# A change to a kernel

A Trainium2 kernel in raw Bass. Each change is traced through the code before it is run; then its result is given, and at the end why.

## The inputs

From the reference program:

~~~python
D_MODEL = 2048
BATCH = 1
SEQ = 256
DEPTH = 1
DEC_BATCH = 8
DEC_SEQ = 8
PAST_LEN = 256
PAGE_SIZE = 128
F32 = jnp.float32
N_META = 16
RMS_EPS = 1e-6
M_H = 4
M_DK = 128
M_DV = 256
M_CHUNK = 64
F_BIAS_INIT = 3.0
A_H = 8
A_DH = 128
IDX_H = 16
IDX_D = 64
TOPK_MAX = 256
Q_BLOCK = 128
REL_BUCKETS = 32
REL_MAX_DIST = 128
PEER_H = 8
PEER_DQ = 256
N_KEYS = 128
N_EXPERTS = N_KEYS * N_KEYS
PEER_TOPK = 16
PEER_BLOCK = 128
IN_SPLITS = (M_H * M_DK, M_H * M_DK, M_H * M_DV, M_H * M_DV, M_H, M_H,
             A_H * A_DH, A_H * A_DH, A_H * A_DH, IDX_H * IDX_D, IDX_D, IDX_H)
P_IN = sum(IN_SPLITS)
MIX = M_H * M_DV + A_H * A_DH
kernel_name = 'mlstm_dsa_peer_hybrid_step'
_drawn_inputs = setup_inputs
def setup_inputs(seed: int = 0) -> dict:
    key = jax.random.key(seed)
    ks = jax.random.split(key, 24)
    n_pages = PAST_LEN // PAGE_SIZE
    n_used = DEC_BATCH * n_pages
    n_pool = n_used + max(1, n_used // 4)
    def nrm(k, shape, s):
        return jax.random.normal(k, shape, F32) * s
    page_table = jax.random.permutation(ks[8], n_pool)[:n_used].reshape(DEC_BATCH, n_pages).astype(jnp.int32)
    return {
        'x_prompt': nrm(ks[0], (BATCH, SEQ, D_MODEL), 1.0),
        'x_sample': nrm(ks[1], (DEC_BATCH, DEC_SEQ, D_MODEL), 1.0),
        'cache_k': nrm(ks[2], (DEPTH, n_pool, PAGE_SIZE, A_H, A_DH), 1.0),
        'cache_v': nrm(ks[3], (DEPTH, n_pool, PAGE_SIZE, A_H, A_DH), 1.0),
        'cache_kidx': nrm(ks[4], (DEPTH, n_pool, PAGE_SIZE, IDX_D), 1.0),
        'state_C': nrm(ks[5], (DEPTH, DEC_BATCH, M_H, M_DK, M_DV), 0.1),
        'state_n': nrm(ks[6], (DEPTH, DEC_BATCH, M_H, M_DK), 0.1),
        'state_m': nrm(ks[7], (DEPTH, DEC_BATCH, M_H), 1.0),
        'page_table': page_table,
        'meta_tokens': nrm(ks[9], (N_META, D_MODEL), 1.0),
        'rel_bias': nrm(ks[10], (REL_BUCKETS, A_H), 0.5),
        'final_norm_g': 1.0 + nrm(ks[11], (D_MODEL,), 0.02),
        'norm1_g': 1.0 + nrm(ks[12], (DEPTH, D_MODEL), 0.02),
        'w_in': nrm(ks[13], (DEPTH, D_MODEL, P_IN), D_MODEL ** -0.5),
        'b_i': nrm(ks[14], (DEPTH, M_H), 0.1),
        'b_f': F_BIAS_INIT + nrm(ks[15], (DEPTH, M_H), 0.1),
        'mh_norm_g': 1.0 + nrm(ks[16], (DEPTH, M_H * M_DV), 0.02),
        'w_out': nrm(ks[17], (DEPTH, MIX, D_MODEL), MIX ** -0.5),
        'norm2_g': 1.0 + nrm(ks[18], (DEPTH, D_MODEL), 0.02),
        'peer_wq': nrm(ks[19], (DEPTH, D_MODEL, PEER_H * PEER_DQ), D_MODEL ** -0.5),
        'peer_k1': nrm(ks[20], (DEPTH, PEER_H, N_KEYS, PEER_DQ // 2), (PEER_DQ // 2) ** -0.5),
        'peer_k2': nrm(ks[21], (DEPTH, PEER_H, N_KEYS, PEER_DQ // 2), (PEER_DQ // 2) ** -0.5),
        'peer_u': nrm(ks[22], (DEPTH, N_EXPERTS, D_MODEL), D_MODEL ** -0.5),
        'peer_v': nrm(ks[23], (DEPTH, N_EXPERTS, D_MODEL), PEER_H ** -0.5),
    }
def setup_inputs(seed=0):
    import zlib
    import numpy as np
    out = dict(_drawn_inputs(seed))
    spreads = {}
    factors = {'final_norm_g': 8.423, 'b_f': 8.0, 'mh_norm_g': 3.107, 'norm2_g': 3.274}
    for name, (base, spread) in spreads.items():
        noise = np.random.default_rng([zlib.crc32(name.encode()), seed]).standard_normal(out[name].shape)
        drawn = base * np.exp(spread * noise) if base else spread * noise
        out[name] = __import__('jax').numpy.asarray(drawn.astype(out[name].dtype))
    for name, factor in factors.items():
        out[name] = (out[name] * factor).astype(out[name].dtype)
    return out
~~~

## The kernel

This version passes the check below. Parts that the changes do not touch are left out, as marked.

~~~python
from contextlib import ExitStack
import numpy as np
import concourse.bass as bass
from concourse import mybir
ALU = mybir.AluOpType
ACT = mybir.ActivationFunctionType
F32 = mybir.dt.float32
I32 = mybir.dt.int32
U32 = mybir.dt.uint32
FR = mybir.dt.float32r
AX_X = mybir.AxisListType.X
P = 128
D = 2048
KC = D // P
META, SEQ, SB, ST = 16, 256, 8, 8
TP = META + SEQ
TS = SB * ST
T = TP + TS
N = SEQ + TS
MH, DK, DV = 4, 128, 256
AH, DH = 8, 128
IH, ID = 16, 64
TOPK_P = 64
PAST, PAGE = 256, 128
TOPK_S = (PAST + ST) // 4
KS = PAST + ST
QW = AH * ST // 2
QG = AH // 2 * (QW + ST)
NK = 128
PH, PK = 8, 16
BUCKETS = 32
EPS = 1e-6
NEG = -1.0e30
GONE = -3.0e38
C_MQ, C_MK, C_MV, C_MO = 0, 512, 1024, 2048
C_IG, C_FG = 3072, 3076
C_AQ, C_AK, C_AV, C_IQ, C_IK, C_IW = 3080, 4104, 5128, 6152, 7176, 7240
J_MQ, J_MK, J_MV, J_MO, J_AQ, J_AK, J_AV, J_IQ = 0, 4, 8, 16, 24, 32, 40, 48
NJ = 56
TILES = NJ + 2
SLOTS = [*range(J_IQ, J_IQ + 8)]
# ... lines 42 to 44 left out
HEAD_FIRST = 18
IX_FIRST = 34
NO_META = {*range(J_MQ, J_MQ + 4), *range(J_MO, J_MO + 8), *range(J_AQ, J_AQ + 8), *range(J_IQ, J_IQ + 8)}
NAT = [(0, 128), (128, 128), (256, 16), (TP, TS)]
XTILES = [(0, 128), (128, 128), (256, 80)]
NTILES = [(0, 128), (128, 128), (256, 64)]
BTW = 400
RW = 528
NG, ND, NW, NF, NH = 4, 4, 6, 6, 4
NQ = 3
HELD = (KC - 2, KC - 1)
RING = KC - len(HELD)
SEEN = (META + P, TP)
SINCE = (0, 112, 240)
SCORE_AT = (0, 256, 400, 416)
SAMPLE_ORDER = (0, 4, 1, 5, 2, 6, 3, 7)
SAMPLE_BANK = {0: 0, 1: 0, 4: 1, 5: 1, 2: 2, 3: 2, 6: 3, 7: 3}
HD = 1024
HSTEPS = 6
POINTS_B = 2 * KC + 3 + 4 + 2 * KC + 1 + 8
LD = 256
SMALL_LOADS = 11
SM_W = (128, 80)
SM = 208
def bucket_of(rel):
    rel = np.maximum(rel, 0)
    half = BUCKETS // 2
    nf = np.maximum(rel, 1).astype(np.float32)
    scale = np.float32(np.log(128 / half))
    large = half + (np.log(nf / np.float32(half)).astype(np.float32) / scale * np.float32(BUCKETS - half)).astype(np.int32)
    return np.where(rel < half, rel, np.minimum(large, BUCKETS - 1))
def constants():
# ... lines 77 to 80 left out
    out["iota"] = np.tile(np.arange(P), (P, 1))
# ... lines 82 to 92 left out
    out["same_t"] = (p % ST)[:, None] == np.tile(np.arange(ST), SB)[None]
# ... lines 94 to 99 left out
    at, packed, col = {}, [], 0
    for name, a in out.items():
        at[name] = (col, a.shape)
# ... lines 103 to 105 left out
def plan_jobs():
# ... lines 107 to 117 left out
    jobs = [("natki",)]
    jobs += [("nat", i, q) for i in range(4) for q in range(2, 6)]
    jobs += [("bs",)]
    jobs += [("nout",)]
# ... lines 122 to 151 left out
def build(nc, a, o, consts, const_at):
    JOB, HOME, TURN = plan_jobs()
    ctx = ExitStack()
    base = 16512
    def at(name, offset, shape, dt=F32):
        return nc.alloc_sbuf_tensor_at(name, shape, dt, offset=base + offset, align_bytes=4)
    def sem(name):
        return ctx.enter_context(nc.semaphore(name))
    UV_DR = a["peer_uv"]
    ROUNDS = [PH * PK, PH * PK, PH * PK // 2]
    FIRST = [0, PH * PK, 2 * PH * PK]
    TOTAL = sum(ROUNDS)
    COLS = [P, P, TS]
    def tile_of(r):
        t = 0 if r < FIRST[1] else 1 if r < FIRST[2] else 2
        return t, r - FIRST[t]
    APART = tuple(range(3, PH * PK - 4, 4))
    def sums_by(r):
        return r + 1 - sum(1 for n in APART if n <= r)
    def row_used(eng, r):
        if r in APART:
            eng.wait_ge(S["apart_done"], APART.index(r) + 1)
        else:
            eng.wait_ge(S["acc_done"], sums_by(r))
    def rounds_by(point):
        return min(point, POINTS_B) * 3 // 2 + max(0, point - POINTS_B)
    def full_read(eng, n):
        part, k = n // KC, n % KC
        if k == KC - 1:
            take(eng, (("wo", "wq")[part], 0, 3))
        else:
            eng.wait_ge(S["wk_used"], (KC - 1) * part + k + 1)
    def raw_row(n):
        return held[HELD.index(n)] if n in HELD else wf[n % NF]
    def ring_row(part, f, k):
        return RING * f + k if part == 2 else 2 * RING + KC * f + k
    def tail_sync(sp, out):
        def full_rows(w, part, rows_=range(KC)):
            for k in rows_:
                n = KC * part + k
                if n >= NF:
                    full_read(sp, n - NF)
                sp.dma_start(raw_row(n)[:], w[P * k:P * k + P, :]).then_inc(wf_in[n % NF], 16)
# ... lines 195 to 209 left out
        def broadcast(dst, src, done):
            sp.dma_start(dst[:], bass.AP(tensor=src.tensor, offset=src.offset, ap=[[0, P], [1, D]])).then_inc(S[done], 16)
# ... lines 212 to 265 left out
        def sample_turn():
            b = open_bank(("sT2",))
            evacuated(pe, ("sO",))
            for c in range(AH // 2):
                mm = flip(b[:, c * P:(c + 1) * P], outS[:, c * DH:(c + 1) * DH], P)
            close(mm)
        def query(t, q, what):
            b = open_bank((what, t, q))
            evacuated(pe, (("wq" if what == "qt" else "qt"), t, q))
            for n in range(4):
                part = slice((4 * q + n) * P, (4 * q + n + 1) * P)
                if what == "qt":
                    mm = flip(b[:, n * P:(n + 1) * P], qqn[t][:, part], P)
                else:
                    mm = pe.matmul(b[:, n * P:(n + 1) * P], x2T[t][:, 4 * q + n, :], kT12[:, 4 * q + n, :], start=True, stop=True)
            close(mm)
        def first_query(k):
            if k == KC - 4:
                query(0, 0, "qt")
            elif k == KC - 3:
                pe.wait_ge(S["keys_in"], 16)
                query(0, 0, "pS")
            elif k == KC - 2:
                query(0, 1, "qt")
# ... lines 290 to 295 left out
                def cell(k, d):
                    n = KC * part + k
                    pe.wait_ge(S["wk_lo"], n + 1)
                    cols = slice(512 * d, 512 * d + 512)
                    pe.matmul(outs[d][:], lh[:, k, :], wfh[n % NH][:, cols], start=(k == 0), stop=False)
                    pe.matmul(outs[d][:], ll[:, k, :], wfh[n % NH][:, cols], start=False, stop=False)
                    mm = pe.matmul(outs[d][:], lh[:, k, :], wfl[n % NF][:, cols], start=False, stop=(k == KC - 1))
                    if k == KC - 1:
                        close(mm)
                    elif d == 3:
                        mm.then_inc(S["wk_used"], 1)
# ... lines 307 to 375 left out
        def beside():
            point[0] += 1
            while done[0] < rounds_by(point[0]) - 1:
                add_rows(done[0])
                done[0] += 1
# ... lines 381 to 384 left out
    def weight_high(act, n):
        act.wait_ge(wf_in[n % NF], 16 * (n // NF + 1))
        if n >= NH:
            full_read(act, n - NH)
        nc.scalar.copy(wfh[n % NH][:], raw_row(n)[:]).then_inc(S["wk_hi"], 1)
    def weight_low(dve, n):
        dve.wait_ge(S["wk_hi"], n + 1)
        nc.vector.tensor_tensor(wfl[n % NF][:], raw_row(n)[:], wfh[n % NH][:].bitcast(F32), ALU.subtract).then_inc(S["wk_lo"], 1)
    def tail_scalar(act, link):
        def exp_gate(t, h):
            act.wait_ge(S["best_done"], PH * t + h + 1)
            nc.scalar.activation(gate[t][:, h, :], gate[t][:, h, :], ACT.Exp, accum_out=gsum[t][:, h:h + 1]).then_inc(S["gate_exp"], 1)
        def row_squares(t):
            w = COLS[t]
            row_used(act, FIRST[t] + ROUNDS[t] - 1)
            for d in range(4):
                ins = nc.scalar.activation(h1[t][0:w, 512 * d:512 * d + 512], accs[t][d][0:w, :], ACT.Square, accum_out=ssq[0:w, d:d + 1])
            ins.then_inc(S["sums_sq"], 1)
        def row_root(t):
            w = COLS[t]
            act.wait_ge(S["sums_ms"], t + 1)
            nc.scalar.activation(ssq[0:w, 0:1], ssq[0:w, 0:1], ACT.Sqrt).then_inc(S["sums_rms"], 1)
# ... lines 407 to 429 left out
        def evacuate(key, dst):
            b = take(act, key)
            give(nc.scalar.copy(dst, b[:] if len(dst.shape) == 2 else b[:].rearrange("p (n w) -> p n w", n=4)), key)
        def project(g, beside):
            tiles = ((0,), (1, 2))[g]
            def squares_of(t, d):
                evacuated(act, ("wo", t, d))
                part = slice(512 * d, 512 * d + 512)
                return nc.scalar.activation(x2n[t][:, part], h1[t][:, part], ACT.Square, accum_out=nst[t][:, d:d + 1])
# ... lines 439 to 465 left out
            for t in tiles:
                for q in range(4):
                    if g:
                        evacuate(("xt", t, q), x2T[t][:, 4 * q:4 * q + 4, :])
                    else:
                        b = take(act, ("xt", 0, q))
                        nc.scalar.copy(lh[:, 4 * q:4 * q + 4, :], b[:].rearrange("p (n w) -> p n w", n=4)).then_inc(S["lhs_hi"], 1)
                    if q % 2:
                        beside()
# ... lines 475 to 505 left out
        def beside():
            point[0] += 1
            while done[0] < min(rounds_by(point[0]), TOTAL):
                one_gelu(done[0])
                done[0] += 1
            if point[0] in gate_at:
                exp_gate(*gate_at[point[0]])
# ... lines 513 to 517 left out
        row_root(2)
    def tail_pool(pool):
        take(pool, ("wq", 0, 3))
        for t in range(3):
            if t == 2:
                pool.wait_ge(S["c_rows"], 1)
            ids = expert2 if t == 2 else expert[t]
            for j in range(ROUNDS[t]):
                r = FIRST[t] + j
                if t < 2 and j % PK == 0:
                    pool.wait_ge(S["e_done"], PH * t + j // PK + 1)
                if r >= NG:
                    row_used(pool, r - NG)
                nc.gpsimd.indirect_dma_start(out=rows_in[r % NG][:], out_offset=None, in_=UV_DR,
                                             in_offset=bass.IndirectOffsetOnAxis(ap=ids[:, j:j + 1], axis=0)).then_inc(row_in[r % NG], 16)
# ... lines 533 to 535 left out
        def top_pair(tops, places, src):
            link(nc.vector.max(tops[:, 0:8], src))
            link(nc.vector.max_index(places[:, 0:8], tops[:, 0:8], src))
        def next_pair(tops, places, src):
            link(nc.vector.match_replace(src, tops[:, 0:8], src, GONE))
            link(nc.vector.max(tops[:, 8:16], src))
            link(nc.vector.max_index(places[:, 8:16], tops[:, 8:16], src))
        def key_of(n):
            link(nc.vector.tensor_tensor(equal[:], rows3(placef[:, n, :]), cols3(iota[:, 0:PK]), ALU.is_equal))
            link(nc.vector.tensor_tensor(equal[:], equal[:], cols3(bestf[:, n, :]), ALU.mult))
            link(nc.vector.tensor_reduce(slot[:, n, :], equal[:], AX_X, ALU.add))
# ... lines 547 to 570 left out
        def halves():
            dve.wait_ge(S["e_done"], PH * 3)
            dve.wait_ge(S["gate_done"], PH * 3)
            flat = gate[2][:].rearrange("p h k -> p (h k)")
            for n in range(2):
                half = slice(TS * n, TS * n + TS)
                link(nc.vector.tensor_copy(gate2[half, :], flat[half, half]))
                ins = nc.vector.tensor_copy(expert2[half, :], expert[2][half, half])
            ins.then_inc(S["c_rows"], 1)
        def row_mean(t):
            w = COLS[t]
            dve.wait_ge(S["sums_sq"], t + 1)
            link(nc.vector.tensor_reduce(yst[0:w, 0:1], ssq[0:w, 0:4], AX_X, ALU.add))
            nc.vector.tensor_scalar(ssq[0:w, 0:1], yst[0:w, 0:1], 1.0 / D, EPS, ALU.mult, ALU.add).then_inc(S["sums_ms"], 1)
        def row_out(t):
            w = COLS[t]
            dve.wait_ge(S["sums_rms"], t + 1)
            link(nc.vector.reciprocal(yst[0:w, 1:2], ssq[0:w, 0:1]))
            dve.wait_ge(S["gf_in"], 16)
            for d in range(4):
                part = slice(512 * d, 512 * d + 512)
                ins = nc.vector.scalar_tensor_tensor(h1[t][0:w, part], accs[t][d][0:w, :], yst[0:w, 1:2], gf[0:w, part], ALU.mult, ALU.mult)
                if t == 2 or d == 3:
                    ins.then_inc(S["y_done"], 1)
        def one_dot(r):
            t, j = tile_of(r)
            dve.wait_ge(row_in[r % NG], 16 * (r // NG + 1))
            u = rows_in[r % NG][:, 0:D]
            nc.vector.tensor_tensor_reduce(u, u, x2n[t][:], 1.0, 0.0, ALU.mult, ALU.add, dots[t % 2][:, j:j + 1]).then_inc(S["dot_done"], 1)
        def apart(r):
            n = APART.index(r)
            dve.wait_ge(S["weight_done"], r + 1)
            if n:
                dve.wait_ge(S["apart_done"], n)
            nc.vector.scalar_tensor_tensor(h1[0][:], rows_in[r % NG][:, D:2 * D], dots[0][:, r:r + 1], h1[0][:], ALU.mult, ALU.add).then_inc(S["apart_done"], 1)
        def row_work(r):
            t, j = tile_of(r)
            if t and j == 1:
                row_mean(t - 1)
            if t and j == 2:
                row_out(t - 1)
        def project(g, beside):
            tiles = ((0,), (1, 2))[g]
            def add_input(t, d):
                part = slice(512 * d, 512 * d + 512)
                b = take(dve, ("wo", t, d))
                give(nc.vector.tensor_tensor(h1[t][:, part], h1[t][:, part], b[:], ALU.add), ("wo", t, d))
# ... lines 618 to 662 left out
        def samples_twice():
            evacuated(dve, ("sT2",))
            link(nc.vector.tensor_tensor(ident2[:], ident[:, 0:TS], ident[:, TS:P], ALU.add))
            for n in range(2):
                ins = nc.vector.tensor_copy(mix2[:, :, TS * n:TS * n + TS], mixC[:])
            ins.then_inc(S["mix_dup"], 1)
# ... lines 669 to 701 left out
    with ctx:
# ... lines 703 to 708 left out
        PR = 29696
        CH = T * 4
        projT = at("projT", PR, [P, NJ, T])
        xnat = at("xnat", PR, [P, 3, D])
        WR = PR + NJ * CH
        wring = [at(f"wring{s}", WR + s * 16384, [P, KC, LD]) for s in range(2)]
        mixA, mixB = [at(f"mix{n}", WR + 33024 + 8192 * n, [P, KC, P]) for n in range(2)]
        mixC = at("mixC", WR + 33024 + 16384, [P, KC, TS])
        mix = (mixA, mixB, mixC)
        NR = WR + 33024 + KC * CH
# ... lines 719 to 722 left out
        xnh = at("xnh", NR + 512, [P, KC, T], FR)
        xnl = at("xnl", WR + 33024, [P, KC, T], FR)
        wh = [at(f"wh{s}", NR + 22016 + 8192 * s, [P, KC, P], FR) for s in range(2)]
        wl = [at(f"wl{s}", WR + s * 16384, [P, KC, LD], FR) for s in range(2)]
        CS = NR + 41024
        c1 = at("c1", CS, [P, const_at["bucket_hot"][0] - NC0])
        def const(name):
            c, shape = const_at[name]
            return c1[0:shape[0], c - NC0:c - NC0 + shape[1]]
# ... lines 732 to 738 left out
        LATE = PR + 42112
# ... lines 740 to 749 left out
        ccol = at("ccol", cc, [P, 4, MH])
        ecol = at("ecol", cc + 64, [P, 3, MH])
        keep = [at(f"keep{i}", 1792 + 1088 * i, [P, TP]) for i in range(2)]
        wcol = at("wcol", 3968, [P, 2, IH])
        top8 = at("top8", 4096, [P, 8])
        n0 = at("n0", cc + 240, [P, SB, MH])
        abc = at("abc", cc + 368, [P, SB])
        hst = at("hst", cc + 432, [P, 12])
        dlast = at("dlast", cc + 480, [P, 3])
        st = at("st", WR + 31632, [P, 8])
        bi = at("bi", small, [MH, 1])
        bf = at("bf", small + 4, [MH, 1])
        m0 = at("m0", small + 8, [MH, SB])
        pages = at("pages", small + 40, [1, SB * 2], I32)
        nrow = at("nrow", small + 104, [SB * MH, P])
        relb = at("relb", small + 616, [BUCKETS, AH])
        npr = at("npr", small + 648, [P, MH])
        nsa = at("nsa", small + 664, [P, SB * MH])
        nout = at("nout", WR + 33024 + 20480, [SB * MH, P])
        HQ = PR + J_AQ * CH
        gated = at("gated", HQ, [P, 3, SEQ])
        mv_nat = at("mv_nat", HQ + 3072, [P, 4, DV + 1])
        kw = at("kw", HQ + 7200, [P, 3, DK])
        mk_nat = at("mk_nat", HQ + 8736, [TS, DK])
        decayS = at("decayS", HQ + 9248, [TS, TS])
        gatedS = at("gatedS", HQ + 9504, [TS, TS])
        HK = PR + J_AK * CH
        C0 = at("C0", HK, [P, SB, DV + 1])
        cout = at("cout", HK + 8224, [P, DV])
        kwz = at("kwz", HK + 9248, [TS, SB, DK])
        qz = at("qz", HK + 13344, [P, SB, TS // 2 + ST])
        hnorm = [at(f"hnorm{s}", HK + 14624 + 1024 * s, [P, DV]) for s in range(2)]
        hnormS = at("hnormS", HK + 16672, [TS, DV])
        AV = PR + J_AV * CH
        relu = [at(f"relu{s}", AV + 6400 + s * 1088, [P, TP]) for s in range(3)]
        TS0 = NR + 32832
        natk = [at(f"natk{s}", WR + 16896 + s * 2048, [P, 512]) for s in range(2)]
        nki = at("nki", WR + 20992, [P, 4, ID])
        bt = at("bt", 8192, [P, AH, BTW])
        logit = [at(f"logit{s}", PR + 1088 * s, [P, TP]) for s in range(3)]
        probT = [at(f"probT{s}", PR + 3264 + s * 1536, [P, 3, P]) for s in range(2)]
        SI = PR + 16384
        iqz = at("iqz", WR + 24640, [P, SB, P])
        kiT = at("kiT", SI + 4096, [P, SB, KS])
        reluS = at("reluS", WR, [P, SB, KS])
        wz = at("wz", TS0, [P, SB * (TS + ST)])
        kT = [at(f"kT{s}", o_, [P, AH, KS]) for s, o_ in enumerate((NR, 113408))]
        pz = at("pz", 92672, [P, 2, AH, 2 * TS - ST])
        vpage = [at(f"vpage{s}", o_, [P, 2, AH * DH]) for s, o_ in enumerate((PR, PR + 8192, SI))]
        pzn = at("pzn", NR + 38400, [TS, AH, TS])
        newS = at("newS", NR + 40448, [AH * ST, TS])
        same8 = at("same8", NR + 40704, [TS, SB])
        qpad = at("qpad", 100352, [P, NQ, 2 * QG])
        scoreS = at("scoreS", 134752, [TS, KS])
        keepS = at("keepS", TS0 + 4352, [TS, KS])
        biasS = at("biasS", 133696, [AH * ST, KS])
        top8S = at("top8S", TS0 + 5408, [TS, 8])
        logitS = [at(f"logitS{s}", AV + 2304 + s * 1056, [AH * ST, KS]) for s in range(2)]
        stS = at("stS", AV + 4416, [AH * ST, 4])
        outS = at("outS", 8192, [P, AH * DH // 2])
        h1 = [at(f"h1_{n}", 8192 + 8192 * n, [P, D]) for n in range(3)]
        rows_in = [at(f"rows_in{n}", 32768 + 16384 * n, [P, 2 * D]) for n in range(NG)]
        diag = [at(f"diag{n}", 98304 + 512 * n, [P, P]) for n in range(ND)]
        wk = [at(f"wk{n}", 100352 + 4096 * n, [P, HD]) for n in range(NW)]
        full_at = [100352 + 8192 * n for n in range(3)] + [62464 + 8192 * n for n in range(3)]
        wf = [at(f"wf{n}", o_, [P, D]) for n, o_ in enumerate(full_at)]
        wfl = [at(f"wfl{n}", o_, [P, D], FR) for n, o_ in enumerate(full_at)]
        wfh = [at(f"wfh{n}", o_, [P, D], FR) for n, o_ in enumerate((46080, 54272, 29696, 37888))]
        held = [at(f"held{n}", o_, [P, D]) for n, o_ in enumerate((WR + 33024, 162560))]
        lh = at("lh", 16640, [P, KC, P], FR)
        ll = at("ll", 176384, [P, KC, P], FR)
        TK = 124928
        sums = at("sums", TK, [P, PK])
# ... lines 823 to 835 left out
        ident2 = at("ident2", TK + 3168, [P, TS])
        gf = at("gf", WR + 33024, [P, D])
        mix2 = at("mix2", 128512, [P, KC, P])
        x2n = [at(f"x2n{n}", 154368 + 8192 * n, [P, D]) for n in range(3)]
        x2T = [at(f"x2T{n}", o_, [P, KC, P]) for n, o_ in enumerate((178944, WR + 33024 + 8192, 128512))]
        qqn = [at(f"qqn{n}", o_, [P, D]) for n, o_ in enumerate((187136, 178944, 187136))]
        sc = [at(f"sc{n}", o_, [P, 2 * PH, NK]) for n, o_ in enumerate((187136, 178944, 187136))]
# ... lines 843 to 849 left out
        bank = [ctx.enter_context(nc.psum_tensor(f"bank{i}", [P, 512], F32)) for i in range(8)]
        accs = [bank[4:8], bank[0:4], bank[4:8]]
        rb_dram = nc.dram_tensor("rb_dram", (AH, RW), F32).ap()
        bank_free = [sem(f"bank_free{i}") for i in range(8)]
        mm_ready = sem("mm_ready")
        S = {n: sem(n) for n in (
# ... lines 856 to 870 left out
        def take(eng, key):
            eng.wait_ge(mm_ready, JOB[key] + 1)
            return bank[HOME[key]]
        def give(ins, key):
            return ins.then_inc(bank_free[HOME[key]], 1)
        def evacuated(eng, key):
            eng.wait_ge(bank_free[HOME[key]], TURN[key] + 1)
        def banks_idle(eng, key, which=range(8)):
            for b in which:
                n = sum(1 for k in JOB if HOME[k] == b and JOB[k] <= JOB[key])
                if n > 0:
                    eng.wait_ge(bank_free[b], n)
        def tile_width(n):
            return SM_W[n] if n < 2 else P
        def tile_tokens(n):
            return META if n >= 2 and SLOTS[n - 2] in NO_META else 0
        def evacuated_by(n):
            return ("proj_lo", 2 * (n // 4) + n % 4 + 1) if n % 4 < 2 else ("proj_hi", 2 * (n // 4) + n % 4 - 1)
# ... lines 889 to 894 left out
        def _(sp):
            def out(dst, src):
                outs_sent[0] += 1
                sp.dma_start(dst, src).then_inc(S["out_sent"], 16)
            def load_block(b):
                if b >= 2:
                    sp.wait_ge(S["proj_mm"], 2 * (b - 1))
                if b == 0:
                    dst, src = wring[0][:, :, 0:SM], a["w_small"].rearrange("(k p) n -> p k n", p=P)
                else:
                    j = SLOTS[2 * (b - 1)]
                    col = C_MQ + P * j if j < J_AQ else C_AQ + P * (j - J_AQ)
                    dst, src = wring[b % 2][:], a["w_in"][0].rearrange("(k p) n -> p k n", p=P)[:, :, col:col + LD]
                sp.dma_start(dst, src).then_inc(S[f"w_in{b % 2}"], 16)
# ... lines 909 to 943 left out
            def load_C(h):
                sp.dma_start(C0[:, :, 0:DV], a["state_C"][0][:, h].rearrange("b k v -> k b v")).then_inc(S["c_in"], 16)
            for b in range(5, TILES // 2):
                load_block(b)
                if b == HEAD_FIRST // 2:
                    evacuated(sp, ("bt", AH - 1))
                    load_C(0)
                h, part = divmod(b - HEAD_FIRST // 2 - 2, 2)
                if part == 0 and 0 <= h < MH:
                    for g in range(4):
                        evacuated(sp, ("sC", h, g))
                    sp.dma_start(o["C_sample"][0][:, h].rearrange("b k v -> k b v"), C0[:, :, 0:DV]).then_inc(S["c_sent"], 16)
                    sp.wait_ge(S["c_sent"], 16 * (h + 1))
                    if h + 1 < MH:
                        load_C(h + 1)
                elif part == 1 and 0 <= h < MH:
                    evacuated(sp, ("mC", h))
                    sp.dma_start(o["C_prompt"][0, 0, h], cout[:]).then_inc(S["cout_sent"], 16)
            def rows_out(name, i, c=None):
                c0_, w_ = NAT[i]
                if i < 3:
                    dst = o[f"{name}_prompt"][0, 0]
                    dst = dst.rearrange("t h d -> t (h d)") if name != "kidx" else dst
                    dst = dst[c0_:c0_ + w_]
                else:
                    dst = o[f"{name}_sample"][0].rearrange("b t h d -> (b t) (h d)") if name != "kidx" \
                        else o[f"{name}_sample"][0].rearrange("b t d -> (b t) d")
                if c is not None:
                    dst = dst[:, c:c + 512]
                return dst
            evacuated(sp, ("natki",))
            for i, (_, w_) in enumerate(NAT):
                sp.dma_start(rows_out("kidx", i), nki[0:w_, i, :]).then_inc(S["ki_sent"], 16)
            for i, (_, w_) in enumerate(NAT):
                evacuated(sp, ("nat", i, 3))
                evacuated(sp, ("nat", i, 2))
                sp.dma_start(rows_out("v", i), av_nat[0:w_, i, :]).then_inc(S["v_sent"], 16)
                for q in (4, 5):
                    evacuated(sp, ("nat", i, q))
                    sp.dma_start(rows_out("k", i, 512 * (q - 4)), natk[q % 2][0:w_, :])\
                        .then_inc(S[f"natk_sent{q % 2}"], 16)
            sp.dma_start(o["m_prompt"][0].rearrange("a h -> h a"), mrow[:, TP - 1:TP], allow_slow_non_contiguous=True).then_inc(S["m_sent"], 16)
            sp.dma_start(o["m_sample"][0].rearrange("b h -> h b"),
                         mrow[:, TP:T].rearrange("h (b t) -> h b t", t=ST)[:, :, ST - 1], allow_slow_non_contiguous=True).then_inc(S["m_sent"], 16)
            evacuated(sp, ("nout",))
            out(o["n_prompt"][0, 0], nrow[0:MH, :])
            out(o["n_sample"][0].rearrange("b h d -> (b h) d"), nout[:])
            for s in range(2):
                sp.wait_ge(S[f"natk_sent{s}"], 64)
            sp.wait_ge(S["ki_sent"], 64)
            sp.wait_ge(S["mix_done"], 3)
            sp.wait_ge(S["cout_sent"], 64)
            sp.wait_ge(S["v_sent"], 64)
            page = [sp.value_load(pages[0:1, n:n + 1], min_val=0, max_val=a["cache_v"].shape[1] - 1) for n in range(2 * SB)]
            def load_keys(b):
                for g in range(2):
                    sp.dma_start(kT[b % 2][:, :, P * g:P * g + P], a["keys_t"][page[2 * b + g]]).then_inc(S[f"k_in{b % 2}"], 16)
            def load_values(b):
                for g in range(2):
                    sp.dma_start(vpage[b % 3][:, g, :], a["cache_v"][0, page[2 * b + g]].rearrange("t h d -> t (h d)")).then_inc(S[f"v_in{b % 3}"], 16)
            for b in range(SB):
                for g in range(2):
                    sp.dma_start(kiT[:, b, P * g:P * g + P], a["kidx_t"][page[2 * b + g]]).then_inc(S["ki_in"], 16)
            sp.wait_ge(S["m_sent"], 32)
            evacuated(sp, ("bs",))
            load_keys(0)
            load_keys(1)
            evacuated(sp, ("aO", 1, AH - 1))
            for b in range(3):
                load_values(b)
            take(sp, ("sL", 0))
            load_keys(2)
            for b in range(2, SB):
                if b + 1 < SB:
                    take(sp, ("sL", b - 1))
                    load_keys(b + 1)
# ... lines 1020 to 1026 left out
        def _(pe):
            def open_bank(key):
                if TURN[key]:
                    pe.wait_ge(bank_free[HOME[key]], TURN[key])
                return bank[HOME[key]]
            def close(mm):
                mm.then_inc(mm_ready, 1)
            def flip(out_, in_, rows):
                return pe.transpose(out_, in_, ident[0:rows, 0:rows])
            def index_step(i, h):
                e = ID * (h % 2)
                t0 = META + P * i
                b = open_bank(("ix", i, h))
                close(pe.matmul(b[:, 0:SEEN[i]], projT[e:e + ID, J_IQ + h // 2, t0:t0 + P], ikT[e:e + ID, 0:SEEN[i]], start=True, stop=True))
# ... lines 1041 to 1100 left out
            def head_states(h):
                pe.wait_ge(S["kwz_done"], h + 1)
                for n, q in enumerate(SAMPLE_ORDER):
                    g = SAMPLE_BANK[q]
                    rows_ = slice(TS // 2 * (q // 4), TS // 2 * (q // 4) + TS // 2)
                    b = open_bank(("sC", h, g)) if q % 2 == 0 else bank[HOME["sC", h, g]]
                    mm = pe.matmul(b[:, DV * (q % 2):DV * (q % 2) + DV], kwz[rows_, q, :], mv_nat[rows_, 3, 0:DV], start=True, stop=True)
                    if q % 2:
                        close(mm)
# ... lines 1110 to 1181 left out
            for i, (c, w) in enumerate(NAT):
                for q, j in ((2, J_AV), (3, J_AV + 4), (4, J_AK), (5, J_AK + 4)):
                    b = open_bank(("nat", i, q))
                    for n in range(4):
                        mm = flip(b[0:w, n * P:(n + 1) * P], projT[:, j + n, c:c + w], P)
# ... lines 1187 to 1232 left out
            def head_tokens(h):
                return heads_out[TS * (h % 2):TS * (h % 2) + TS, DH * (h // 2):DH * (h // 2) + DH]
# ... lines 1235 to 1276 left out
        def _(act):
            steps = [0]
            def link(ins):
                steps[0] += 1
                ins.then_inc(S["act_step"], 1)
                act.wait_ge(S["act_step"], steps[0])
            def row_square(i):
                w = XTILES[i][1]
                act.wait_ge(S[f"x_in{i}"], (32, 16, 32)[i])
                nc.scalar.activation(squares[0:w, :], xnat[0:w, i, :], ACT.Square, accum_out=rms1[0:w, i:i + 1]).then_inc(S["square"], 1)
                act.wait_ge(S["mean_done"], i + 1)
                nc.scalar.activation(rms1[0:w, i:i + 1], rms1[0:w, i:i + 1], ACT.Sqrt).then_inc(S["rms_done"], 1)
            def token_high(i):
                c, w = XTILES[i]
                for q in range(4):
                    b = take(act, ("x", i, q))
                    nc.scalar.copy(xnh[:, 4 * q:4 * q + 4, c:c + w], b[:, 0:4 * w].rearrange("p (n w) -> p n w", n=4)).then_inc(S["xnh_done"], 1)
            def high(n):
                b, w = n // 2, tile_width(n)
                if n % 2 == 0:
                    act.wait_ge(S[f"w_in{b % 2}"], 16 * (b // 2 + 1))
                if n >= 2:
                    act.wait_ge(S["proj_mm"], n - 1)
                nc.scalar.copy(wh[n % 2][:, :, 0:w], wring[b % 2][:, :, P * (n % 2):P * (n % 2) + w]).then_inc(S["w_hi"], 1)
            def tile_out(n):
                act.wait_ge(S["proj_mm"], n + 1)
                t0 = tile_tokens(n)
                if n == 0:
                    ins = nc.scalar.copy(ikT[:], bank[0][:, 0:T])
                elif n == 1:
                    ins = nc.scalar.mul(iwT[:], bank[1][64:64 + IH, 0:T], scale_i)
                else:
                    ins = nc.scalar.copy(projT[:, SLOTS[n - 2], t0:T], bank[n % 4][:, t0:T])
                ins.then_inc(S["proj_lo"], 1)
            def index_relu(i, h):
                k = i * IH + h
                if k >= 3:
                    act.wait_ge(S["relu_used"], k - 2)
                b = take(act, ("ix", i, h))
                give(nc.scalar.activation(relu[k % 3][:, 0:SEEN[i]], b[:, 0:SEEN[i]], ACT.Relu), ("ix", i, h))
            def head_decay(h):
                for f in range(2):
                    b = take(act, ("nV", h, f))
                    nc.scalar.copy(mv_nat[:, 0:2, P * f:P * f + P], b[:, 0:2 * P].rearrange("p (j e) -> p j e", j=2))
                    nc.scalar.copy(mv_nat[0:META, 2, P * f:P * f + P], b[0:META, 2 * P:3 * P])
                    give(nc.scalar.copy(mv_nat[0:TS, 3, P * f:P * f + P], b[0:TS, 3 * P:4 * P]), ("nV", h, f))
                act.wait_ge(S["decay_raw"], 2 * h + 1)
                for j in range(3):
# ... lines 1325 to 1353 left out
            token_high(0)
            row_square(2)
            token_high(1)
            token_high(2)
            for n in range(TILES + 2):
                if n < TILES:
                    high(n)
                if n >= 2 and (n - 2) % 4 < 2:
                    tile_out(n - 2)
                if IX_FIRST < n <= IX_FIRST + IH:
                    for k in (2 * (n - 1 - IX_FIRST), 2 * (n - 1 - IX_FIRST) + 1):
                        index_relu(*divmod(k, IH))
                if n == 4:
                    act.wait_ge(S["gates"], 1)
                    link(nc.scalar.activation(tmp[:], tmp[:], ACT.Exp, scale=-1.0))
                    nc.scalar.activation(tmp[:], tmp[:], ACT.Ln, bias=1.0).then_inc(S["gates_ln"], 1)
                elif n == 9:
                    act.wait_ge(S["rows_done"], 1)
                    nc.scalar.activation(erow[:], mrow[:], ACT.Exp, scale=-1.0)
                    nc.scalar.activation(wrow[:, TP:T], wrow[:, TP:T], ACT.Exp).then_inc(S["rows_exp"], 1)
                elif HEAD_FIRST < n <= HEAD_FIRST + 4 * MH and (n - HEAD_FIRST) % 4 == 1:
                    if n == HEAD_FIRST + 1:
                        act.wait_ge(S["head_zero"], 1)
                    head_decay((n - HEAD_FIRST - 1) // 4)
                elif HEAD_FIRST < n <= HEAD_FIRST + 4 * MH and (n - HEAD_FIRST) % 4 == 2:
                    head_squares((n - HEAD_FIRST - 2) // 4)
                elif n == 38:
                    name, count = evacuated_by(2 + SLOTS.index(J_MO + 7))
                    act.wait_ge(S[name], count)
                    link(nc.scalar.activation(projT[:, J_MO:J_MO + 8, META:T], projT[:, J_MO:J_MO + 8, META:T], ACT.Sigmoid))
            b = take(act, ("natki",))
            for i, (_, w) in enumerate(NAT):
                ins = nc.scalar.copy(nki[0:w, i, :], b[0:w, ID * i:ID * i + ID])
            give(ins, ("natki",))
            for i, (_, w) in enumerate(NAT):
                for q in (4, 5):
                    if i:
                        act.wait_ge(S[f"natk_sent{q % 2}"], 16 * i)
                    b = take(act, ("nat", i, q))
                    give(nc.scalar.copy(natk[q % 2][0:w, :], b[0:w, :]), ("nat", i, q))
            for i in range(2):
                for h in range(AH + 3):
                    if h < AH:
                        k = i * AH + h
                        act.wait_ge(S["logit_done"], k + 1)
                        nc.scalar.activation(logit[k % 3][:, 0:SEEN[i]], logit[k % 3][:, 0:SEEN[i]], ACT.Exp, bias=st[:, k % 2:k % 2 + 1], scale=-1.0,
                                             accum_out=st[:, 2 + k % 2:3 + k % 2]).then_inc(S["exp_done"], 1)
                    if h < SB and i:
                        b = take(act, ("sI", h))
                        give(nc.scalar.activation(reluS[:, h, :], b[:, 0:KS], ACT.Relu), ("sI", h))
                    if 2 <= h < AH + 2:
                        k = i * AH + h - 2
                        b = take(act, ("aP", i, h - 2))
                        nc.scalar.copy(probT[k % 2][:, 0:1 + i, :], b[:, 0:(1 + i) * P].rearrange("p (n w) -> p n w", n=1 + i))
                        give(nc.scalar.copy(probT[k % 2][0:META, 1 + i, :], b[0:META, (1 + i) * P:(2 + i) * P]), ("aP", i, h - 2))
                    if h >= 3:
                        b = take(act, ("aO", i, h - 3))
                        give(nc.scalar.copy(mix[i][:, AH + h - 3, :], b[:, 0:P]), ("aO", i, h - 3))
            act.wait_ge(S["pz_zero"], 1)
            act.wait_ge(S["m_sent"], 32)
            act.wait_ge(S["mix_done"], 3)
            nc.scalar.copy(lh[:], mixA[:]).then_inc(S["lhs_hi"], 1)
            for q in range(SB + 1):
                if q < SB:
                    act.wait_ge(S["logitS_done"], q + 1)
                    nc.scalar.activation(logitS[q % 2][:], logitS[q % 2][:], ACT.Exp, bias=stS[:, q % 2:q % 2 + 1],
                                         accum_out=stS[:, 2 + q % 2:3 + q % 2]).then_inc(S["expS_done"], 1)
                if q:
                    n = q - 1
                    b = take(act, ("sP", n))
                    if n:
                        act.wait_ge(S["sO_done"], n)
                    give(nc.scalar.copy(pz[:, 0:2, :, TS - ST:TS], b[:, 0:2 * AH * ST].rearrange("p (n h t) -> p n h t", n=2, h=AH)), ("sP", n))
            for n in range(2):
                weight_high(act, n)
            b = take(act, ("sO",))
            give(nc.scalar.copy(outS[:], b[:]), ("sO",))
            weight_high(act, 2)
            b = take(act, ("sT2",))
            give(nc.scalar.copy(mixC[:, AH:2 * AH, :], b[:].rearrange("p (h t) -> p h t", h=AH)), ("sT2",))
            tail_scalar(act, link)
        @block.gpsimd
        def _(pool):
            def fill_queries(q):
                cells_ = qpad[:, q % NQ, :].rearrange("p (h x) -> p h x", x=QW + ST)[:, :, 0:ST]
                nc.gpsimd.tensor_copy(cells_, projT[:, J_AQ:J_AQ + AH, TP + ST * q:TP + ST * q + ST]).then_inc(S["qpad_done"], 1)
            evacuated(pool, ("gcols",))
            for h in range(AH):
                evacuated(pool, ("bt", h))
            nc.gpsimd.memset(mv_nat[:, :, DV:DV + 1], 1.0)
            nc.gpsimd.memset(gated[:], 0.0)
            nc.gpsimd.memset(qz[:], 0.0).then_inc(S["head_zero"], 1)
            for h in range(MH):
                pool.wait_ge(S["decay_done"], 2 * h + 2)
                pool.wait_ge(S["mk_copied"], h + 1)
                keys_ = mk_nat[:].rearrange("p (a k) -> p a k", a=1).to_broadcast([TS, SB, DK])
                ends = decayS[:].rearrange("p (b t) -> p b t", t=ST)[:, :, ST - 1:ST].to_broadcast([TS, SB, DK])
                nc.gpsimd.tensor_tensor(kwz[:], keys_, ends, ALU.mult).then_inc(S["kwz_done"], 1)
            pool.wait_ge(S["proj_mm"], TILES)
            nc.gpsimd.memset(wz[:], 0.0)
            nc.gpsimd.memset(iqz[:], 0.0).then_inc(S["iqz_zero"], 1)
            pool.wait_ge(S["iqz_zero"], 1)
            for n in range(2):
                rows_ = slice(ID * n, ID * n + ID)
                for c in range(IH // 2):
                    ins = nc.gpsimd.tensor_copy(iqz[rows_, :, (2 * c + n) * ST:(2 * c + n + 1) * ST],
                                                projT[rows_, J_IQ + c, TP:T].rearrange("p (b t) -> p b t", t=ST))
                ins.then_inc(S["iqz_half"], 1)
                pool.wait_ge(S["iqz_half"], n + 1)
            evacuated(pool, ("nat", 3, 3))
            nc.gpsimd.memset(qpad[:], 0.0).then_inc(S["qpad_zero"], 1)
            nc.gpsimd.memset(pz[:], 0.0).then_inc(S["pz_zero"], 1)
            pool.wait_ge(S["qpad_zero"], 1)
            for q in range(NQ):
                fill_queries(q)
            evacuated(pool, ("nout",))
            nc.gpsimd.tensor_copy(kiT[:, :, PAST:KS], ikT[:, TP:T].rearrange("p (b t) -> p b t", t=ST)).then_inc(S["iqz_done"], 1)
            for q in range(SB):
                if q >= 2:
                    take(pool, ("sL", q - 2))
                nc.gpsimd.tensor_copy(kT[q % 2][:, :, PAST:KS], projT[:, J_AK:J_AK + AH, TP + ST * q:TP + ST * q + ST]).then_inc(S["knew_done"], 1)
                if NQ <= q + 1 < SB:
                    fill_queries(q + 1)
            tail_pool(pool)
        @block.vector
        def _(dve):
            steps = [0]
            def link(ins):
                steps[0] += 1
                ins.then_inc(S["vec_step"], 1)
                dve.wait_ge(S["vec_step"], steps[0])
            def row_scale(i):
                w = XTILES[i][1]
                r, s = rms1[0:w, i:i + 1], rms1[0:w, 3 + i:4 + i]
                dve.wait_ge(S["square"], i + 1)
                nc.vector.tensor_scalar(r, r, 1.0 / D, EPS, ALU.mult, ALU.add).then_inc(S["mean_done"], 1)
                dve.wait_ge(S["rms_done"], i + 1)
                link(nc.vector.reciprocal(s, r))
                dve.wait_ge(S["g1_in"], 16)
                nc.vector.scalar_tensor_tensor(xnat[0:w, i, :], xnat[0:w, i, :], s, g1[0:w, :], ALU.mult, ALU.mult).then_inc(S["xn_done"], 1)
            def token_low(i):
                c, w = XTILES[i]
                for q in range(4):
                    b = take(dve, ("x", i, q))
                    dve.wait_ge(S["xnh_done"], 4 * i + q + 1)
                    give(nc.vector.tensor_tensor(xnl[:, 4 * q:4 * q + 4, c:c + w], b[:, 0:4 * w].rearrange("p (n w) -> p n w", n=4),
                                                 xnh[:, 4 * q:4 * q + 4, c:c + w].bitcast(F32), ALU.subtract), ("x", i, q))
            def low(n):
                w = tile_width(n)
                dve.wait_ge(S["w_hi"], n + 1)
                part = slice(P * (n % 2), P * (n % 2) + w)
                ring = n // 2 % 2
                nc.vector.tensor_tensor(wl[ring][:, :, part], wring[ring][:, :, part], wh[n % 2][:, :, 0:w].bitcast(F32), ALU.subtract).then_inc(S["w_lo"], 1)
            def tile_out(n):
                dve.wait_ge(S["proj_mm"], n + 1)
                t0 = tile_tokens(n)
                nc.vector.tensor_copy(projT[:, SLOTS[n - 2], t0:T], bank[n % 4][:, t0:T]).then_inc(S["proj_hi"], 1)
            def gate_inputs():
                b = bank[1]
                dve.wait_ge(S["proj_mm"], 2)
                nc.vector.tensor_scalar(li[:], b[0:MH, 0:T], bi[:, 0:1], None, ALU.add)
                nc.vector.tensor_scalar(mrow[:], b[32:32 + MH, 0:T], bf[:, 0:1], None, ALU.add).then_inc(S["gate_rows"], 1)
                dve.wait_ge(S["gate_rows"], 1)
                link(nc.vector.tensor_scalar(tmp[:], mrow[:], -1.0, None, ALU.mult))
                nc.vector.tensor_tensor(tmp[:], tmp[:], mrow[:], ALU.max).then_inc(S["gates"], 1)
            def scans(spans):
                for c, w, start in spans:
                    nc.vector.tensor_tensor_scan(bcum[:, c:c + w], lf[:, c:c + w], tmp[:, c:c + w], 0.0, ALU.add, ALU.add)
                    ins = nc.vector.tensor_tensor_scan(mrow[:, c:c + w], lf[:, c:c + w], li[:, c:c + w], start, ALU.add, ALU.max)
                link(ins)
            def gate_rows():
                link(nc.vector.tensor_tensor(rrow[:], bcum[:], mrow[:], ALU.subtract))
                nc.vector.tensor_tensor(crow[:], li[:], bcum[:], ALU.subtract)
                nc.vector.tensor_tensor(wrow[:, TP:T].rearrange("h (b t) -> h b t", t=ST), rrow[:, TP:T].rearrange("h (b t) -> h b t", t=ST),
                                        m0[:].rearrange("h (b a) -> h b a", a=1).to_broadcast([MH, SB, ST]), ALU.add).then_inc(S["rows_done"], 1)
            def index_sum(i, h):
                evacuated(dve, ("ix", i, h))
                k = i * IH + h
                w = SEEN[i]
                if h == 0:
                    ins = nc.vector.tensor_scalar(keep[i][:, 0:w], relu[k % 3][:, 0:w], wcol[:, i, 0:1], None, ALU.mult)
                else:
                    ins = nc.vector.scalar_tensor_tensor(keep[i][:, 0:w], relu[k % 3][:, 0:w], wcol[:, i, h:h + 1], keep[i][:, 0:w], ALU.mult, ALU.add)
                ins.then_inc(S["relu_used"], 1)
                dve.wait_ge(S["relu_used"], k + 1)
            def best_eight(i, n):
                causal = const("causal_p")[:, i * TP:i * TP + SEEN[i]]
                scores = keep[i][:, 0:SEEN[i]]
                if n == 0:
                    link(nc.vector.tensor_tensor(scores, scores, causal, ALU.add))
                link(nc.vector.max(top8[:], scores))
                link(nc.vector.match_replace(scores, top8[:], scores, GONE))
                if n == TOPK_P // 8 - 1:
                    link(nc.vector.tensor_scalar(scores, scores, -2.0e38, NEG, ALU.is_gt, ALU.mult))
                    link(nc.vector.tensor_tensor(scores, scores, causal, ALU.add))
# ... lines 1549 to 1570 left out
            def head_norm(h):
                b = [take(dve, key) for key in (("mN", h, 0), ("mN", h, 1), ("sN", h))]
                dve.wait_ge(S["den"], 3 * (h + 1))
                link(nc.vector.tensor_tensor(hst[:, 0:3], hst[:, 0:3], ecol[:, :, h], ALU.max))
                link(nc.vector.scalar_tensor_tensor(hst[:, 6:9], hst[:, 0:3], EPS, hst[:, 0:3], ALU.mult, ALU.mult))
                dve.wait_ge(S["ssq"], 3 * (h + 1))
                nc.vector.scalar_tensor_tensor(hst[:, 3:6], hst[:, 3:6], 1.0 / DV, hst[:, 6:9], ALU.mult, ALU.add).then_inc(S["var"], 1)
                dve.wait_ge(S["rms"], h + 1)
                link(nc.vector.reciprocal(hst[:, 9:12], hst[:, 3:6]))
                for i in range(2):
                    give(nc.vector.tensor_scalar(hnorm[i][:], b[i][:, 0:DV], hst[:, 9 + i:10 + i], None, ALU.mult), ("mN", h, i))
                give(nc.vector.tensor_scalar(hnormS[:], b[2][0:TS, 0:DV], hst[0:TS, 11:12], None, ALU.mult), ("sN", h))
            def head_states(h):
                for g, pair in enumerate(((0, 1), (4, 5), (2, 3), (6, 7))):
                    b = take(dve, ("sC", h, g))
                    for q in pair:
                        ins = nc.vector.scalar_tensor_tensor(C0[:, q, 0:DV], C0[:, q, 0:DV], abc[:, q:q + 1], b[:, DV * (q % 2):DV * (q % 2) + DV], ALU.mult, ALU.add)
                    give(ins, ("sC", h, g))
# ... lines 1589 to 1668 left out
            for i, (_, w) in enumerate(NAT):
                for q in (2, 3):
                    b = take(dve, ("nat", i, q))
                    give(nc.vector.tensor_copy(av_nat[0:w, i, (q - 2) * 512:(q - 1) * 512], b[0:w, :]), ("nat", i, q))
            b = take(dve, ("bs",))
            give(nc.vector.tensor_copy(biasS[:], b[0:AH * ST, 0:KS]), ("bs",))
# ... lines 1675 to 1744 left out
INS = ["x_prompt", "x_sample", "cache_k", "cache_v", "cache_kidx", "state_C", "state_n", "state_m", "page_table",
       "meta_tokens", "rel_bias", "final_norm_g", "norm1_g", "w_in", "b_i", "b_f", "mh_norm_g", "w_out", "norm2_g",
       "peer_wq", "peer_k1", "peer_k2", "peer_u", "peer_v"]
OUTS = [("y_prompt", (1, SEQ, D)), ("y_sample", (SB, ST, D)),
# ... lines 1749 to 1752 left out
def kernel(**inputs):
# ... lines 1754 to 1757 left out
    for name in INS:
# ... lines 1759 to 1762 left out
        a[name] = nc.dram_tensor(f"in_{name}", arrays[f"in_{name}"].shape, dt, kind="ExternalInput").ap()
    for name, shape in OUTS:
        o[name] = nc.dram_tensor(f"out_{name}", shape, F32, kind="ExternalOutput").ap()
# ... lines 1766 to 1772 left out
    a["w_small"] = nc.dram_tensor("in_w_small", small.shape, F32, kind="ExternalInput").ap()
    arrays["in_peer_uv"] = np.concatenate([arrays.pop("in_peer_u")[0], arrays.pop("in_peer_v")[0]], 1)
    a["peer_uv"] = nc.dram_tensor("in_peer_uv", arrays["in_peer_uv"].shape, F32, kind="ExternalInput").ap()
# ... lines 1776 to 1778 left out
    for name in ("keys_t", "kidx_t"):
        a[name] = nc.dram_tensor(f"in_{name}", arrays[f"in_{name}"].shape, F32, kind="ExternalInput").ap()
    keys = np.stack([arrays.pop("in_peer_k1")[0], arrays.pop("in_peer_k2")[0]], 1)
    arrays["in_keys"] = np.ascontiguousarray(keys.transpose(3, 0, 1, 2).reshape(P, 2 * PH * NK))
    a["keys"] = nc.dram_tensor("in_keys", arrays["in_keys"].shape, F32, kind="ExternalInput").ap()
    const_at, packed = constants()
    arrays["in_constants"] = packed
    consts = nc.dram_tensor("in_constants", packed.shape, F32, kind="ExternalInput").ap()
# ... lines 1787 to 1790 left out
~~~

## The check

Each version is built for the chip and then run in the instruction-level simulator with its race detector on. The run must end, and the outputs must be finite and agree with the reference within bounds. A version can fail by a data race, a semaphore race, a deadlock, NaN or inf, wrong values, a read of memory that it has not written, or a refusal by the build. The simulator fills memory that was never written with NaN and refuses most reads of bytes that still belong to an earlier tile.

## Change 1, to the kernel above

~~~diff
--- before.py
+++ after.py
@@ -783,7 +783,7 @@
         AV = PR + J_AV * CH
         relu = [at(f"relu{s}", AV + 6400 + s * 1088, [P, TP]) for s in range(3)]
         TS0 = NR + 32832
-        natk = [at(f"natk{s}", WR + 16896 + s * 2048, [P, 512]) for s in range(2)]
+        natk = [at(f"natk{s}", WR + s * 2048, [P, 512]) for s in range(8)]
         nki = at("nki", WR + 20992, [P, 4, ID])
         bt = at("bt", 8192, [P, AH, BTW])
         logit = [at(f"logit{s}", PR + 1088 * s, [P, TP]) for s in range(3)]
@@ -980,7 +980,7 @@
                 sp.dma_start(rows_out("v", i), av_nat[0:w_, i, :]).then_inc(S["v_sent"], 16)
                 for q in (4, 5):
                     evacuated(sp, ("nat", i, q))
-                    sp.dma_start(rows_out("k", i, 512 * (q - 4)), natk[q % 2][0:w_, :])\
+                    sp.dma_start(rows_out("k", i, 512 * (q - 4)), natk[2 * i + q % 2][0:w_, :])\
                         .then_inc(S[f"natk_sent{q % 2}"], 16)
             sp.dma_start(o["m_prompt"][0].rearrange("a h -> h a"), mrow[:, TP - 1:TP], allow_slow_non_contiguous=True).then_inc(S["m_sent"], 16)
             sp.dma_start(o["m_sample"][0].rearrange("b h -> h b"),
@@ -1387,10 +1387,8 @@
             give(ins, ("natki",))
             for i, (_, w) in enumerate(NAT):
                 for q in (4, 5):
-                    if i:
-                        act.wait_ge(S[f"natk_sent{q % 2}"], 16 * i)
                     b = take(act, ("nat", i, q))
-                    give(nc.scalar.copy(natk[q % 2][0:w, :], b[0:w, :]), ("nat", i, q))
+                    give(nc.scalar.copy(natk[2 * i + q % 2][0:w, :], b[0:w, :]), ("nat", i, q))
             for i in range(2):
                 for h in range(AH + 3):
                     if h < AH:
@@ -1400,6 +1398,9 @@
                                              accum_out=st[:, 2 + k % 2:3 + k % 2]).then_inc(S["exp_done"], 1)
                     if h < SB and i:
                         b = take(act, ("sI", h))
+                        if h == 0:
+                            for n in range(2):
+                                act.wait_ge(S[f"natk_sent{n}"], 64)
                         give(nc.scalar.activation(reluS[:, h, :], b[:, 0:KS], ACT.Relu), ("sI", h))
                     if 2 <= h < AH + 2:
                         k = i * AH + h - 2
@@ -1468,6 +1469,8 @@
                 fill_queries(q)
             evacuated(pool, ("nout",))
             nc.gpsimd.tensor_copy(kiT[:, :, PAST:KS], ikT[:, TP:T].rearrange("p (b t) -> p b t", t=ST)).then_inc(S["iqz_done"], 1)
+            for n in range(2):
+                pool.wait_ge(S[f"natk_sent{n}"], 64)
             for q in range(SB):
                 if q >= 2:
                     take(pool, ("sL", q - 2))
~~~

### Trace

1. Hunks, in the diff's order.
 - Allocation: `natk` goes from two tiles at `WR + 16896` to eight tiles `[P, 512]` at `WR + s * 2048`.
 - SP: the k-output DMA reads `natk[2 * i + q % 2]`; its semaphore is still `natk_sent{q % 2}`.
 - ACT, nat loop: the `natk_sent` wait at `16 * i` is removed, and the copy writes `natk[2 * i + q % 2]`.
 - ACT, attention loop: for `i == 1, h == 0`, waits for both `natk_sent` at 64 before the first `reluS` write.
 - Pool: waits for both `natk_sent` at 64 before the `kT` new-key copies.

2. Addresses. T = 16 + 256 + 64 = 336, so CH = 1344 and WR = 29696 + 56*1344 = 104960. Each `natk` tile is 512*4 = 2048 bytes, so the eight cover 104960..121344. Printed tiles over those bytes are:
 - `wring[0]` and `wl[0]`: 104960..121344, exactly the same span.
 - `reluS`: 8*264*4 = 8448 bytes, 104960..113408.
 - `kT[1]`: 113408..121856.
 - The tail's `wf[0..2]`, `wfl[0..2]` and `wk`, from 100352 upwards.

 `qpad` is 3*320*4 = 3840 bytes and ends at 104192, below WR. `nki` starts at 125952, `iqz` at 129600 and `st` at 136592, all above. The first `natk` byte is therefore a projection-ring byte, and the last readers of that ring matter.

3. Can the first ACT copy overwrite `wl[0]` while the projection still reads it? TILES is 58, so the last block is 28, and `b % 2` is 0: the last two tiles, 56 and 57, use ring 0. The old location lay in ring 1, so this exposure is new. ACT's program runs `for n in range(TILES + 2)` with `tile_out(n - 2)` when `(n - 2) % 4 < 2`. 56 % 4 = 0 and 57 % 4 = 1, so ACT takes both, and tile 57 makes it execute `act.wait_ge(S["proj_mm"], n + 1)` with 58. That count needs the last tile's matmuls, which consume what `low(57)` wrote; `low(57)` reads `wring[0]` and writes `wl[0]` first. The ring load of block 28 was awaited by ACT in `high(56)`. The product body is left out, but `proj_mm` is the same count that guards `load_block` overwriting a ring. ACT reaches nat only after that wait, so the ring's readers and writers are all behind it.

4. Index ranges: i runs 0..3 and q is 4 or 5, so 2*i + q % 2 gives 0,1 then 2,3 then 4,5 then 6,7. All eight indices exist, and each is written once. SP uses the same expression. Rows are `[0:w]` for the copy and `[0:w_]` for the DMA, both from NAT: 128, 128, 16, 64. No unwritten row is sent. The operand is a fp32 PSUM read to an SBUF write on ScalarE, as in the removed form.

5. Does removing `act.wait_ge(S[f"natk_sent{q % 2}"], 16 * i)` leave a reuse unguarded inside the nat loop? With i = 1, q = 4 the copy writes tile 2, whereas tile 0 is still being sent; these are disjoint. No tile is rewritten by the loop, so nothing there needs the wait. The read side stays with `evacuated(sp, ("nat", i, q))`, which waits for ACT's `give` on that bank before the DMA is issued.

6. The semaphore total: `natk_sent0` receives 16 at q = 4 for four values of i, which is 64, and `natk_sent1` likewise at q = 5. Several DMAs on one semaphore may now be in flight. The Trainium skill's DMA page warns that intermediate counts can then be met by a mixture of transfers, and that only the full count proves landing. Every remaining printed wait on these semaphores is at 64, the total of all increments, so no partial mixture satisfies one.

7. `reluS`: can ACT's first write beat a DMA still reading tiles 0..4? The order is `take(act, ("sI", 0))`, then `if h == 0` waits for both at 64, then the activation on `reluS[:, 0, :]`. For h = 1..7 the same queue is already past it. Bytes 104960..113408 are released.

8. `kT[1]` has two writers.
 - SP `load_keys(1)` comes after `for s in range(2): sp.wait_ge(S[f"natk_sent{s}"], 64)` in SP's own order, then after `evacuated(sp, ("bs",))`.
 - Pool writes columns 256..263 of each head of `kT[1]` at q = 1; head 0's columns are at 114432, inside tile 4. The added wait sits before `for q in range(SB)`, so q = 0 (`kT[0]` at NR, elsewhere) and q = 1 both follow it.

 Without that wait `evacuated(pool, ("nout",))` alone would not prove the DMAs finished; the added lines do prove it. Later trips follow on the same queue.

9. The tail's `wf[0..2]` loads start at 100352 and reach 124928. They are issued by SP after its own wait at 64. ACT's `weight_high` waits for those loads and writes `wfh` elsewhere.

10. Can a new wait close a cycle? The eight DMAs need ACT's nat copies and, for `evacuated(sp, ("nat", i, 3))`, DVE's copies. ACT's nat loop precedes its attention loop, so its new wait depends on nothing later in its queue. Pool's new wait follows `fill_queries`, `iqz_done`, `qpad_zero` and `pz_zero`, so the signals that earlier stages could need are already issued. What it delays is `knew_done` and what follows it in Pool's queue; SP reaches the nat DMAs before `load_keys`, and the printed SP nat section waits for no Pool semaphore. Pool already waits for `("nout",)`, a job after the nat ones. The graph is acyclic on the printed lines.

11. Did the removed wait order anything else? It told ACT that SP had passed its earlier C-state work. Between the nat loop and the new wait at i = 1, ACT writes `logit` in place and `st` behind `logit_done`, `probT` behind `take`, and `mix[0]`. None is a source of an SP DMA in the printed lines. `lh` and `pz` keep `m_sent`, `mix_done` and `pz_zero`. From i = 1 on ACT knows more than before, since it holds the full 64 rather than 48.

12. Tiles in the left-out allocation lines (`av_nat` among them) cannot be placed from the page. Passing `reluS` and `kT[1]` already fill this span during attention, which makes a long-lived tenant such as `av_nat`, read by `aO`, impossible there; a short-lived one between projection and nat remains unseen.

13. Weighing: no fault follows from the printed lines. The riskiest new access is Pool's new-key copy into `kT[1]` over tiles 4..7, closed by `pool.wait_ge(S[f"natk_sent{n}"], 64)`; next is the first copy over ring 0, closed by ACT's `proj_mm` wait at 58. The forecast is that the version passes, with the unseen allocations as the remaining doubt.

Verdict before the run: it passes the check (chance of passing: 90 in 100).

### Result

The version passed the check. It also gave the right result on a Trainium2 chip.

## Why change 1 passed

A near version failed with a data race:

~~~text
RaceCondition: Single-core race (core 0)
WRITE(kT1_141) without proper synchronization with prior op READ(natk4_125) that updates natk_sent0 to 48, but this WRITE only waited on natk_sent0 >= 0. The prior op is SDMA packets on HWDGE queue of SP (qSPDynamicHW) engines 0,1,2,3,4,5,6,7,8,9,10,11,12,13,14,15 (#81 on engine 0).
Prior Instruction I-391 :  SP DMACopy wait:S[bank_free3]>=4 out=[dt.float32@out_k_prompt_set+262144:[[1024, 16], [1, 512]]] in=[dt.float32@natk4_125_set:[[512, 16], [1, 512]]] queue=qSPDynamicHW mode=Copy oob_is_err=True cce_op=AluOpType.bypass single_packet=False ant_dge_precooked=True  update:S[natk_sent0]+=16
[cut]
~~~

From that version to this one:

~~~diff
--- before.py
+++ after.py
@@ -1470,4 +1470,6 @@
             evacuated(pool, ("nout",))
             nc.gpsimd.tensor_copy(kiT[:, :, PAST:KS], ikT[:, TP:T].rearrange("p (b t) -> p b t", t=ST)).then_inc(S["iqz_done"], 1)
+            for n in range(2):
+                pool.wait_ge(S[f"natk_sent{n}"], 64)
             for q in range(SB):
                 if q >= 2:
~~~

The easiest place to break is Pool's new-key copy into `kT[1]`. In the earlier kernel `natk` began at `WR + 16896` = 121856, exactly where `kT[1]` (113408 plus 8448 bytes) ends, so no wait was needed. The eight new tiles cover 104960 to 121344, and tiles 4 to 7 lie partly or wholly under `kT[1]`.

`evacuated(pool, ("nout",))` shows that a PSUM bank was drained, not that SP's k-output DMAs have finished reading. The added `pool.wait_ge(S[f"natk_sent{n}"], 64)` supplies that. Each semaphore gets four increments of 16, so 64 is the total; the Trainium skill's DMA page says only the full count proves completion.

The near version lacks just those two lines. Its message names `READ(natk4_125)`, the 16-row transfer at output offset 262144, hence i = 2, q = 4, against `WRITE(kT1_141)` that "only waited on natk_sent0 >= 0". The message as shown is cut before any writing instruction. It is likely Pool's copy at q = 1: SP's key loads follow its own wait at 64. Head 0's columns start at 114432, inside tile 4 (113152 to 115200).

`reluS` is covered by ACT's wait at 64, and ring 0 by `tile_out(57)` waiting for `proj_mm` at 58.

The trace in hindsight. The forecast was right. Step 8 decided it: it placed Pool's write at 114432 in tile 4 and said that `evacuated(pool, ("nout",))` alone would not prove the DMAs finished, which is the pair the near version's message reports. The addresses, the eight indices, the totals of 64 and the count of 58 recount correctly. Step 3 leaned on the left-out product body for what `proj_mm` proves, step 10 on partly unseen queues for the absence of a cycle, and step 12 on unseen allocations. The result settles these doubts for this version: the run ended, with no race reported over those bytes, and the chip result was right as well.

To carry over. When a staging buffer is enlarged over bytes that other tiles use later, list every later writer of each overlapped tile, on every engine, and check that each is ordered behind the DMAs still reading the buffer, as here by a wait for their full completion count.
